# A change to a kernel

A Trainium2 kernel in raw Bass. Each change is traced through the code before it is run; then its result is given, and at the end why.

## The inputs

From the reference program:

~~~python
D_MODEL = 2048
BATCH = 1
SEQ = 512
DEPTH = 1
CHUNK = 64
HEAD_DIM = 64
EPS = 1e-5
A_Q_HEADS = 16
A_KV_HEADS = 4
A_GROUP = A_Q_HEADS // A_KV_HEADS
A_WINDOW = 128
A_PREV_CHUNKS = A_WINDOW // CHUNK - 1
A_WIDTH = A_Q_HEADS * HEAD_DIM
A_KV_WIDTH = A_KV_HEADS * HEAD_DIM
B_HEADS = 16
B_PREV_CHUNKS = 8
B_REL_CLIP = 256
B_WIDTH = B_HEADS * HEAD_DIM
IN_WIDTH = A_WIDTH + 2 * A_KV_WIDTH + 3 * B_WIDTH
D_FF = 4 * D_MODEL
NEG_INF = -1e30
kernel_name = "gated_chunk_hybrid_swa_relbias_encoder"
_drawn_inputs = setup_inputs
def setup_inputs(seed: int = 0) -> dict:
    key = jax.random.key(seed)
    ks = jax.random.split(key, 16)
    f32 = jnp.float32
    def w(k, shape, fan_in):
        return jax.random.normal(k, shape, f32) * (fan_in ** -0.5)
    return {
        "x": jax.random.normal(ks[0], (BATCH, SEQ, D_MODEL), f32),
        "norm_mix_g": 1.0 + 0.05 * jax.random.normal(ks[1], (DEPTH, D_MODEL), f32),
        "w_in": w(ks[2], (DEPTH, D_MODEL, IN_WIDTH), D_MODEL),
        "a_sinks": 0.5 * jax.random.normal(ks[3], (DEPTH, A_KV_HEADS, A_GROUP), f32),
        "b_rel_bias": 0.1 * jax.random.normal(ks[4], (DEPTH, B_HEADS, 2 * B_REL_CLIP + 1), f32),
        "w_branch_a": w(ks[5], (DEPTH, A_WIDTH, D_MODEL), A_WIDTH),
        "w_branch_b": w(ks[6], (DEPTH, B_WIDTH, D_MODEL), B_WIDTH),
        "w_gate": w(ks[7], (DEPTH, D_MODEL, 2 * D_MODEL), D_MODEL),
        "w_out": w(ks[8], (DEPTH, D_MODEL, D_MODEL), D_MODEL),
        "norm_mlp_g": 1.0 + 0.05 * jax.random.normal(ks[9], (DEPTH, D_MODEL), f32),
        "w_mlp_in": w(ks[10], (DEPTH, D_MODEL, D_FF), D_MODEL),
        "w_mlp_out": w(ks[11], (DEPTH, D_FF, D_MODEL), D_FF),
        "norm_final_g": 1.0 + 0.05 * jax.random.normal(ks[12], (D_MODEL,), f32),
    }
def setup_inputs(seed=0):
    import zlib
    import numpy as np
    out = dict(_drawn_inputs(seed))
    spreads = {}
    factors = {'norm_mix_g': 4.055, 'a_sinks': 52.776, 'b_rel_bias': 8.0, 'norm_mlp_g': 2.921}
    for name, (base, spread) in spreads.items():
        noise = np.random.default_rng([zlib.crc32(name.encode()), seed]).standard_normal(out[name].shape)
        drawn = base * np.exp(spread * noise) if base else spread * noise
        out[name] = __import__('jax').numpy.asarray(drawn.astype(out[name].dtype))
    for name, factor in factors.items():
        out[name] = (out[name] * factor).astype(out[name].dtype)
    return out
~~~

## The kernel

This version passes the check below. Parts that the changes do not touch are left out, as marked.

~~~python
from contextlib import ExitStack
import numpy as np
import concourse.bass as bass
from concourse import mybir
F32 = mybir.dt.float32
F32R = mybir.dt.float32r
ALU = mybir.AluOpType
ACT = mybir.ActivationFunctionType
AX = mybir.AxisListType
P = 128
D = 2048
SEQ = 512
CHUNK = 64
DH = 64
A_HEADS, A_KV, B_HEADS = 16, 4, 16
HEADS = A_HEADS + B_HEADS
# ... lines 17 to 22 left out
KB = D // P
TT = SEQ // P
CB = 256
KU = 4
QC = 512
LAND, SPLIT = 4, 2
KP = KB // 2
FORMS = 7
SUBS = D_FF // CB
UP_UNITS = 4 * SUBS
IN_TURN = ((0, 0), (0, 1), (1, 0), (1, 1), (0, 2), (0, 3), (1, 2), (1, 3))
# ... lines 34 to 39 stand in the diff
PIECES = 2 * FORMS
LAST_FORMS = (0, 1, 2, 3, 5, 4, 6)
RING, RAW_SLOTS, FORM_SLOTS = 4, 12, 10
# ... lines 43 to 46 left out
BLOCK_OF, SUM_OF = {0: 0, 3: 3, 5: 2}, {1: 0, 4: 1, 2: 2, 6: 3}
FORM_ORDER = (6, 1, 4, 0, 2, 3, 5)
FORMS_AT = {7: (6,), 8: (1,), 10: (4,), 11: (0,), 12: (2,), 13: (3, 5)}
ADDED = (None, (1, 1, 0), (0, 1, 1), (0, 0, 0), (1, 1, 1), (0, 1, 0), (1, 0, 0))
STRIP = 512
REL_ROW = 640
BLOCKS = ([("k", "a", 0), ("q", "a", 0), ("v", "a", 0), ("q", "a", 1), ("k", "b", 0), ("q", "a", 2),
# ... lines 54 to 59 left out
UNITS1 = KU * len(BLOCKS)
# ... lines 61 to 68 left out
def slot_of(mixer, g):
# ... lines 70 to 75 stand in the diff
    return 16 * sum(2 if summed_in_dram(k) else 1 for k in range(n % 3, n + 1, 3))
def form_places():
    now, spare, places = list(range(FORMS)), list(range(FORMS, FORM_SLOTS)), []
    for _ in range(CHUNKS):
# ... lines 80 to 101 left out
    return max(i for i in range(TT) if tiles[i][2] == tiles[t][2]) + 1
# ... lines 103 to 111 stand in the diff
    x_tiles = x[0].rearrange("(t p) d -> p t d", p=P)
    x_blocks = x_features.rearrange("(k p) s -> p k s", p=P)
# ... lines 114 to 116 left out
    win, wga, wba, wbb = rows(w_in), rows(w_gate), rows(w_branch_a), rows(w_branch_b)
    wout = rows(w_out)
    with ExitStack() as ctx:
        def sb(name, shape, dt=F32, into=ctx):
            return into.enter_context(nc.sbuf_tensor(name, shape, dt))
        def sem(name):
            return ctx.enter_context(nc.semaphore(name))
        bank = ctx.enter_context(nc.psum_tensor("bank", [P, 8, 512], F32))
# ... lines 125 to 130 left out
        gains = sb("gains", [P, 2, KB])
# ... lines 132 to 134 left out
        rms_row = sb("rms_row", [P, SEQ])
        mixers = ExitStack()
        landing = sb("landing", [P, LAND, 1024], F32, mixers)
        w_hi = sb("w_hi", [P, SPLIT, 1024], F32R, mixers)
        w_lo = sb("w_lo", [P, SPLIT, 1024], F32R, mixers)
        xn_hi = sb("xn_hi", [P, KB, SEQ], F32R, mixers)
        xn_lo = sb("xn_lo", [P, KB, SEQ], F32R, mixers)
# ... lines 142 to 158 left out
        row_sum = sb("row_sum", [P, TT], F32, first_phase)
# ... lines 160 to 168 stand in the diff
        up_lo1 = sb("up_lo1", [P, FORMS, CB], F32R, up_phase)
# ... lines 170 to 215 left out
        raw_forms = sb("raw_forms", [P, FORMS, 2, 4, CB], F32, down_sums)
# ... lines 217 to 222 stand in the diff
        form_hi = [(form_hi_a, form_hi_b)[k // 4][:, k % 4] for k in range(KP)]
# ... lines 224 to 232 left out
        feat = stream[:].rearrange("p (k s) -> p k s", k=KB)
        gate = side[:].rearrange("p (s m b n) -> p s m b n", s=2, m=2, b=2)
# ... lines 235 to 240 stand in the diff
        def v_part(s, part):
# ... lines 242 to 295 left out
        scaled_ready = sem("scaled_ready")
        unit_landed = [sem(f"unit_landed{s}") for s in range(LAND)]
        unit_hi = sem("unit_hi")
        unit_lo = sem("unit_lo")
        unit_used = sem("unit_used")
# ... lines 301 to 303 left out
        gate_ready = sem("gate_ready")
# ... lines 305 to 316 left out
        pv_done = sem("pv_done")
        att_lo = sem("att_lo")
# ... lines 319 to 324 stand in the diff
        merged_hi = sem("merged_hi")
# ... lines 326 to 360 left out
        dve_scaled = sem("dve_scaled")
# ... lines 362 to 370 stand in the diff
        SQUARED_X = 4 * 2
# ... lines 372 to 378 left out
        def up_products(s, j0, j1, step=1):
            group = bank[:, up_bank(s):up_bank(s) + 4, :].rearrange("p b (h n) -> p (b h) n", n=CB)
# ... lines 381 to 386 stand in the diff
        @block.sync
        def _(sp):
            def load(b, u, src, width):
                s = u % LAND
                if not (isinstance(b, int) and b == 0):
                    sp.wait_ge(unit_lo, 4 * b + (u - LAND + 1))
                dst = landing[:, s, :].rearrange("p (k n) -> p k n", n=width)
                sp.dma_start(dst, src).then_inc(unit_landed[s], 16)
            def load_block(b, w, col, units=4):
                for u in range(units):
                    load(b, u, w[:, KU * u:KU * (u + 1), bass.ds(col, CB)], CB)
# ... lines 398 to 414 left out
            for c, (kind, mixer, i) in enumerate(BLOCKS):
# ... lines 416 to 419 left out
                for u in range(KU):
# ... lines 421 to 443 left out
                        strip(1)
# ... lines 445 to 463 stand in the diff
                for f in range(4):
                    part = slice(32 * f, 32 * (f + 1))
                    cols = slice(c * CB + 64 * f, c * CB + 64 * (f + 1))
                    sp.dma_start(h_rows[:, cols].rearrange("(t j) e -> j t e", j=32),
# ... lines 468 to 473 stand in the diff
                        sp.dma_start(feat[:, 2 * c:2 * c + 2, :], x_turned[:, 2 * c:2 * c + 2, :])\
# ... lines 475 to 552 left out
            for t in range(TT):
                for scaled_half, half in ((act_scaled, t // 2), (dve_scaled, 1 - t // 2)):
# ... lines 555 to 558 left out
                    sp.dma_start(out_tiles[:, t, cols], x_tok[:, t, cols]).then_inc(stored, 16)
            sp.wait_ge(stored, 16 * 2 * TT)
        @block.scalar
        def _(act):
            def split(b, u):
# ... lines 564 to 570 stand in the diff
                elif i == 1:
# ... lines 572 to 574 left out
                nc.scalar.activation(xn_hi[:, i, :], feat[:, i, :], ACT.Copy,
                                     scale=gains[:, 0, i:i + 1]).then_inc(norm_hi, 1)
# ... lines 577 to 682 left out
            act.wait_ge(scores_done, HEADS)
            def outputs_hi(groups):
# ... lines 685 to 732 stand in the diff
                    for n in HELD_BY[kp]:
                        act.wait_ge(h_stored[n], 16 * 4)
# ... lines 735 to 742 stand in the diff
# ... lines 743 to 850 left out
        def _(dve):
            steps = [0]
            def step(ins):
                steps[0] += 1
                ins.then_inc(stat_step, 1)
# ... lines 856 to 864 stand in the diff
                step(nc.vector.tensor_reduce(total, squares[:, t0:t1, :], AX.X, ALU.add))
                nc.vector.tensor_scalar(v, total, 1.0 / D, EPS, ALU.mult, ALU.add).then_inc(var_ready, 1)
# ... lines 867 to 884 left out
            def by_token(blocks):
                return rms_row[:].unsqueeze(1).broadcast_to([P, blocks, SEQ])
# ... lines 887 to 1021 left out
            for n in range(2 * KU, UNITS1 + 1):
# ... lines 1023 to 1036 left out
                    scale_block(m // KU)
# ... lines 1038 to 1115 stand in the diff
                dve.wait_ge(unit_used, 4 * (B3 + n) + 4)
                h = feat[:, 2 * c:2 * c + 2, :]
                nc.vector.tensor_tensor(h, h, bank[:, out_pair(n):out_pair(n) + 2, :], ALU.add).then_inc(block_added, 1)
# ... lines 1119 to 1132 left out
            def form_sums(k0, k1, before):
                dve.wait_ge(block_raw, KB)
                dve.wait_ge(form_summed, before)
                def form(f):
                    return form_raw_b[:, k0:k1, f, :]
                nc.vector.tensor_tensor(form(1), form(7), form(6), ALU.subtract).then_inc(form_summed, 1)
                nc.vector.scalar_tensor_tensor(out=form(2), in0=form(4), scalar=-1.0, in1=form(6), op0=ALU.mult,
                                               op1=ALU.subtract).then_inc(form_summed, 1)
                dve.wait_ge(form_summed, before + 2)
                nc.vector.tensor_tensor(form(5), form(3), form(2), ALU.add).then_inc(form_summed, 1)
            def form_low(kp):
                dve.wait_ge(form_hi_done, kp + 1)
                nc.vector.tensor_tensor(form_lo[kp], form_raw[kp][:, 0:FORMS, :], form_hi[kp].bitcast(F32),
# ... lines 1146 to 1154 stand in the diff
                    if n > 0 and n < 7 and u == 2:
# ... lines 1156 to 1368 left out
        def _(pool):
# ... lines 1370 to 1385 left out
            def totals(m, part):
# ... lines 1387 to 1411 left out
                else:
# ... lines 1413 to 1419 stand in the diff
            def block_sum(c, f):
# ... lines 1421 to 1444 left out
        def _(pe):
            def product(dst, a_hi, a_lo, b_hi, b_lo, start, stop, **kw):
                nc.tensor.matmul(dst, a_hi, b_hi, start=start, stop=False, **kw)
                nc.tensor.matmul(dst, a_hi, b_lo, start=False, stop=False, **kw)
                return nc.tensor.matmul(dst, a_lo, b_hi, start=False, stop=stop, **kw)
# ... lines 1450 to 1454 left out
            def first_block():
                for u in range(KU):
# ... lines 1457 to 1463 left out
                    for k in range(KU):
                        i = KU * u + k
                        pe.wait_ge(norm_lo, i + 1)
                        if i == 1:
                            pe.wait_ge(unit_lo, 1)
                        for nb in range(2):
                            cols = slice(nb * P, (nb + 1) * P)
                            ins = product(bank[:, nb, :], wh[:, k, cols], wl[:, k, cols], xn_hi[:, i, :],
                                          xn_lo[:, i, :], i == 0, i == KB - 1)
# ... lines 1473 to 1481 stand in the diff
                        ins = product(bank[:, pair + nb, :], wh[:, k, cols], wl[:, k, cols],
                                      x_hi[:, k0 + k, :], x_lo[:, k0 + k, :],
                                      first and k == 0, last and k == KU - 1)
                ins.then_inc(unit_used, 1)
            def values(b, u, pair):
                pe.wait_ge(unit_lo, 4 * b + (u + 1))
# ... lines 1488 to 1551 left out
            for n in range(KU, UNITS1):
# ... lines 1553 to 1564 left out
                if n in SCORES_AT:
# ... lines 1566 to 1603 stand in the diff
                    if n == 0:
# ... lines 1605 to 1685 left out
def kernel(**inputs):
# ... lines 1687 to 1692 left out
    norm_gains = np.stack([inputs["norm_mix_g"].reshape(KB, P).T, mlp_gain], axis=1)
    x_turned = inputs["x"][0].T.reshape(8, 4, 2, 32, SEQ).transpose(1, 3, 0, 2, 4).reshape(P, KB, SEQ)
    w_out = inputs["w_out"].reshape(D, 8, 4, 2, 32).transpose(0, 1, 3, 2, 4).reshape(1, D, D)
    w_up = inputs["w_mlp_in"].reshape(2, 4, 4, 2, 32, D_FF).transpose(0, 1, 3, 2, 4, 5).reshape(2, 4, 2, P, SUBS, 2, P)
    up_units = np.stack([w_up[k, ..., n, :].transpose(3, 0, 2, 1, 4) for k, n in ((0, 1), (0, 0), (1, 0), (1, 1))],
# ... lines 1698 to 1708 stand in the diff
        args.append(nc.dram_tensor(f"in_{name}", a.shape, _mybir.dt.from_np(a.dtype), kind="ExternalInput").ap())
# ... lines 1710 to 1713 left out
~~~

## The check

Each version is built for the chip and then run in the instruction-level simulator with its race detector on. The run must end, and the outputs must be finite and agree with the reference within bounds. A version can fail by a data race, a semaphore race, a deadlock, NaN or inf, wrong values, a read of memory that it has not written, or a refusal by the build. The simulator fills memory that was never written with NaN and refuses most reads of bytes that still belong to an earlier tile.

## Change 1, to the kernel above

~~~diff
--- before.py
+++ after.py
@@ -34,6 +34,12 @@
 UP_ORDER = (list(IN_TURN) + [(s, v) for s in range(2, SUBS - 2) for v in range(4)]
             + [(SUBS - 2 + s, v) for s, v in IN_TURN])
 UP_END = len(IN_TURN)
+KEPT = 2
+GROUPS = 2 * (D // CB - KEPT)
+GATE_UNITS = 4 * GROUPS
+GATE_ORDER = (list(IN_TURN) + [(s, v) for s in range(2, GROUPS - 2) for v in range(4)]
+              + [(GROUPS - 2 + s, v) for s, v in IN_TURN])
+X_BATCHES = (range(0, 4), range(4, 6), range(6, 8))
 UP_FORM = (0, 3, 5, 1, 4, 2, 6)
 CHUNKS = SUBS // 4
 STEPS = 2 * CHUNKS
@@ -70,6 +76,10 @@
     return 1 if mixer == "a" else g % 2
 def up_place(s, v):
     return UP_ORDER.index((s, v))
+def gate_end(s):
+    return GATE_ORDER.index((s, 3))
+def x_batch(kp):
+    return next(b for b, kps in enumerate(X_BATCHES) if kp in kps)
 def summed_in_dram(n):
     return n < UP_END or n >= UP_UNITS - UP_END
 def up_landings(n):
@@ -103,9 +113,10 @@
 PV_BANK = 7
 PROBS = sum(n for _, n, _, _, _ in head_tiles(HEADS - 1))
 def build(nc, x, w_in, a_sinks, b_rel_bias, w_branch_a, w_branch_b, w_gate, w_out,
-          norm_final_g, x_features, norm_gains, identity_in, alibi_in, up_units, x_turned, up_ends, down_blocks, out):
+          norm_final_g, x_features, norm_gains, identity_in, alibi_in, up_units, x_turned, up_ends, down_blocks, gate_units, out):
     rel_rows = nc.dram_tensor("rel_rows", (B_HEADS, REL_ROW), F32, kind="Internal").ap()
     h_rows = nc.dram_tensor("h_rows", (SEQ, D), F32, kind="Internal").ap()
+    yb_rows = nc.dram_tensor("yb_rows", (D // CB - KEPT, P, 2, SEQ), F32, kind="Internal").ap()
     hidden_rows = nc.dram_tensor("hidden_rows", (CHUNKS, 4, P, 4, CB), F32, kind="Internal").ap()
     up_totals = nc.dram_tensor("up_totals", (2, 4, P, UP_END, CB), F32, kind="Internal").ap()
     down_totals = nc.dram_tensor("down_totals", (CHUNKS, 2, 4, P, 4, QC), F32, kind="Internal").ap()
@@ -160,9 +171,43 @@
         sink_exp = sb("sink_exp", [P, TT], F32, first_phase)
         row_inv = sb("row_inv", [P, TT], F32, first_phase)
         first_phase.close()
-        at_hi = sb("at_hi", [P, KB, SEQ], F32R, mixers)
-        at_lo = sb("at_lo", [P, KB, SEQ], F32R, mixers)
+        at_a_hi = sb("at_a_hi", [P, KB // 2, SEQ], F32R, mixers)
+        at_a_lo = sb("at_a_lo", [P, KB // 2, SEQ], F32R, mixers)
+        at_b_hi = sb("at_b_hi", [P, KB // 2, SEQ], F32R, mixers)
+        at_b_lo = sb("at_b_lo", [P, KB // 2, SEQ], F32R, mixers)
         mixers.close()
+        gate_phase = ExitStack()
+        gate_raw12 = sb("gate_raw12", [P, 2, 8, CB], F32, gate_phase)
+        gate_hi1 = sb("gate_hi1", [P, FORMS, CB], F32R, gate_phase)
+        gate_lo1 = sb("gate_lo1", [P, FORMS, CB], F32R, gate_phase)
+        gate_first = sb("gate_first", [P, 2, CB], F32, gate_phase)
+        x_raw_a = sb("x_raw_a", [P, 4, 8, CB], F32, gate_phase)
+        x_hi_a = sb("x_hi_a", [P, 4, FORMS, CB], F32R, gate_phase)
+        gate_hi0 = sb("gate_hi0", [P, FORMS, CB], F32R, gate_phase)
+        gate_lo0 = sb("gate_lo0", [P, FORMS, CB], F32R, gate_phase)
+        gate_mix = sb("gate_mix", [P, FORMS, CB], F32, gate_phase)
+        x_raw_b = sb("x_raw_b", [P, 2, 8, CB], F32, gate_phase)
+        x_hi_b = sb("x_hi_b", [P, 2, FORMS, CB], F32R, gate_phase)
+        sb("gate_pad_a", [P, CB], F32, gate_phase)
+        x_raw_c = sb("x_raw_c", [P, 2, 8, CB], F32, gate_phase)
+        x_hi_c = sb("x_hi_c", [P, 2, FORMS, CB], F32R, gate_phase)
+        sb("gate_pad_b", [P, 2, CB], F32, gate_phase)
+        gate_raw0 = sb("gate_raw0", [P, 8, CB], F32, gate_phase)
+        yb_back = sb("yb_back", [P, 2, SEQ], F32, gate_phase)
+        gate_phase.close()
+        x_lows = ExitStack()
+        sb("x_lows_pad_a", [P, 32 * CB], F32, x_lows)
+        x_lo_a = sb("x_lo_a", [P, 4, 8, CB], F32R, x_lows)
+        sb("x_lows_pad_b", [P, 49 * CB], F32, x_lows)
+        x_lo_b = sb("x_lo_b", [P, 2, 8, CB], F32R, x_lows)
+        sb("x_lows_pad_c", [P, 15 * CB], F32, x_lows)
+        x_lo_c = sb("x_lo_c", [P, 2, 8, CB], F32R, x_lows)
+        x_lows.close()
+        out_start = ExitStack()
+        sb("out_start_pad", [P, 176 * CB], F32, out_start)
+        w_start_hi = sb("w_start_hi", [P, 1024], F32R, out_start)
+        w_start_lo = sb("w_start_lo", [P, 1024], F32R, out_start)
+        out_start.close()
         up_phase = ExitStack()
         up_raw01 = sb("up_raw01", [P, 2, 8, CB], F32, up_phase)
         up_hi1 = sb("up_hi1", [P, FORMS, CB], F32R, up_phase)
@@ -217,6 +262,14 @@
         sb("down_sums_pad_c", [P, 20 * CB], F32, down_sums)
         raw_form9 = sb("raw_form9", [P, 2, 4, CB], F32, down_sums)
         down_sums.close()
+        at_hi, at_lo = (at_a_hi, at_b_hi), (at_a_lo, at_b_lo)
+        gate_raw = [gate_raw0[:], gate_raw12[:, 0], gate_raw12[:, 1]]
+        gate_hi, gate_lo = [gate_hi0[:], gate_hi1[:]], [gate_lo0[:], gate_lo1[:]]
+        x_raws, x_his, x_los = (x_raw_a, x_raw_b, x_raw_c), (x_hi_a, x_hi_b, x_hi_c), (x_lo_a, x_lo_b, x_lo_c)
+        x_raw = [x_raws[x_batch(k)][:, k - X_BATCHES[x_batch(k)][0]] for k in range(KP)]
+        x_hi = [x_his[x_batch(k)][:, k - X_BATCHES[x_batch(k)][0]] for k in range(KP)]
+        x_lo = [x_los[x_batch(k)][:, k - X_BATCHES[x_batch(k)][0], 0:FORMS] for k in range(KP)]
+        yb_stage = [yb_back[:], gate_mix[:, 0:4, :].rearrange("p (n h) c -> p n (h c)", n=2)]
         up_raw = [up_raw01[:, 0], up_raw01[:, 1], up_raw2[:]]
         up_hi, up_lo = [up_hi0[:], up_hi1[:]], [up_lo0[:], up_lo1[:]]
         form_raw = [(form_raw_a, form_raw_b)[k // 4][:, k % 4] for k in range(KP)]
@@ -235,6 +288,10 @@
         rms_diagonal = side[:, 3072:3584].rearrange("p (t n) -> p t n", t=TT)
         ones = side[:, 3584:3584 + P]
         scaled = side[:, 2048:4096].rearrange("p (b n) -> p b n", b=4)
+        gate_blocks = gate_mix[:, 0:4, :].rearrange("p (h n) c -> p h n c", h=2)
+        yb_blocks = yb_back[:].rearrange("p n (h c) -> p h n c", h=2)
+        def feat_blocks(nb):
+            return feat[:, 2 * nb:2 * nb + 2, :].rearrange("p n (h c) -> p h n c", h=2)
         rel_table = side[0:B_HEADS, D:D + REL_ROW]
         turned_block = [turned_ahead[:, n] for n in range(TURN_SLOTS)]
         turned_block += [mix[:, 0:4, :].rearrange("p b n -> p (b n)"), hidden_out[:].rearrange("p b n -> p (b n)")]
@@ -319,6 +376,24 @@
         att_ready = sem("att_ready")
         at_hi_done = sem("at_hi_done")
         at_lo_done = sem("at_lo_done")
+        ya_kept = sem("ya_kept")
+        yb_kept = sem("yb_kept")
+        yb_stored = [sem("yb_stored0"), sem("yb_stored1")]
+        yb_landed = sem("yb_landed")
+        x_form_landed = [sem(f"x_form_landed{k}") for k in range(3)]
+        x_form_raw = sem("x_form_raw")
+        x_form_summed = sem("x_form_summed")
+        x_form_hi = sem("x_form_hi")
+        x_form_lo = sem("x_form_lo")
+        gate_landed = [sem(f"gate_landed{k}") for k in range(3)]
+        gate_summed = sem("gate_summed")
+        gate_hi_done = sem("gate_hi_done")
+        gate_lo_done = sem("gate_lo_done")
+        gate_used = sem("gate_used")
+        gate_first_copied = sem("gate_first_copied")
+        gate_mixed = sem("gate_mixed")
+        gate_open = sem("gate_open")
+        gated = sem("gated")
         branch_a = sem("branch_a")
         branch_b = sem("branch_b")
         merged = sem("merged")
@@ -362,9 +437,8 @@
         stored = sem("stored")
         last_tile = sem("last_tile")
         B2 = UNITS1 // 4
-        LOOP2, PER2 = 3, 6
-        B2_END = B2 + LOOP2 * PER2
-        B3 = B2_END + 2
+        BRANCH_UNITS = 4 * (D // CB)
+        B3 = B2 + BRANCH_UNITS // 4
         B4 = B3 + 8
         N_BLOCKS1 = len(BLOCKS)
         NBR = D // CB
@@ -381,6 +455,10 @@
             return group[:, j0:j1:step, :]
         def down_bank(m, j):
             return (((6, 0)[m % 2]), 2, 4, (6, 0)[m % 2], 4, 2, 4)[j]
+        def split_place(b, u):
+            if b == B3 and u == 0:
+                return w_start_hi[:], w_start_lo[:]
+            return w_hi[:, u % SPLIT, :], w_lo[:, u % SPLIT, :]
         def raw_of(i):
             return down_raw[i % RAW_SLOTS].rearrange("p k n -> p (k n)")
         block = ctx.enter_context(nc.Block())
@@ -445,19 +523,53 @@
                     if n - 6 in SCORES_AT and SCORES_AT.index(n - 6) + 2 < HEADS:
                         strip(SCORES_AT.index(n - 6) + 2)
                     n += 1
-            def load_branches(b, nb):
-                for u in range(2):
-                    load(b, u, wba[:, KU * u:KU * (u + 1), bass.ds(nb * CB, CB)], CB)
-                for u in range(2):
-                    load(b, 2 + u, wbb[:, KU * u:KU * (u + 1), bass.ds(nb * CB, CB)], CB)
-            with sp.Fori(0, LOOP2) as i:
-                for j in range(2):
-                    b = i * PER2 + (B2 + 3 * j)
-                    load_branches(b, i * 2 + j)
-                    load_block(b + 1, wga, i * (2 * CB) + (2 + j) * CB)
-                    load_block(b + 2, wga, i * (2 * CB) + (D + (2 + j) * CB))
-            for j in range(2):
-                load_branches(B2_END + j, NBR - 2 + j)
+            def load_x_forms(batch):
+                kps = X_BATCHES[batch]
+                sp.wait_ge(unit_used, UNITS1 + (0, BRANCH_UNITS // 2, BRANCH_UNITS)[batch])
+                for kp in kps:
+                    for i in (kp, kp + KP):
+                        slots = slice(0, 8, 7) if i < KP else slice(3, 7, 3)
+                        sp.dma_start(x_raw[kp][:, slots, :], x_blocks[:, i, :].rearrange("p (h n) -> p h n", h=2))\
+                            .then_inc(x_form_landed[batch], 16)
+            def store_yb(nb):
+                sp.wait_ge(yb_kept, nb - KEPT + 1)
+                sp.dma_start(yb_rows[nb - KEPT], yb_stage[nb % 2]).then_inc(yb_stored[nb % 2], 16)
+            def load_yb(nb):
+                if nb == KEPT:
+                    sp.wait_ge(yb_stored[0], 16 * 3)
+                sp.wait_ge(merged, nb)
+                sp.dma_start(yb_back[:], yb_rows[nb - KEPT]).then_inc(yb_landed, 16)
+            def load_gate(n):
+                s, v = GATE_ORDER[n]
+                if n == 0:
+                    sp.wait_ge(att_ready, HEADS)
+                elif n < 3:
+                    sp.wait_ge(unit_lo, UNITS1 + BRANCH_UNITS - 4 + 2 * n)
+                else:
+                    sp.wait_ge(gate_lo_done, n - 2)
+                sp.dma_start(gate_raw[n % 3][:, 0:4, :].rearrange("p b n -> p (b n)"),
+                             gate_units[s % 2 * (D // CB) + KEPT + s // 2, v]).then_inc(gate_landed[n % 3], 16)
+            for w in range(BRANCH_UNITS):
+                src, nb = (wba, wbb)[w // 16], w % 16 // 2
+                load(B2 + w // 4, w % 4, src[:, KU * (w % 2):KU * (w % 2 + 1), nb * CB:(nb + 1) * CB], CB)
+                if w == 6:
+                    load_x_forms(0)
+                elif w == 20:
+                    load_gate(0)
+                elif w == 22:
+                    load_x_forms(1)
+                elif w in (27, 29, 31):
+                    store_yb((w - 23) // 2)
+            load_gate(1)
+            load_gate(2)
+            load_x_forms(2)
+            for n in range(3, GATE_UNITS):
+                load_gate(n)
+                if n in (3, 4, 5):
+                    store_yb(n + 2)
+                for s in range(1, GROUPS, 2):
+                    if n == min(gate_end(s) + 2, GATE_UNITS - 1):
+                        load_yb(KEPT + s // 2)
             def store_turned(n):
                 c = OUT_BLOCKS[n]
                 sp.wait_ge(block_turned, n + 1)
@@ -468,6 +580,8 @@
                                  turned_block[n][part].rearrange("p (t e) -> p t e", e=64)).then_inc(h_stored[n], 16)
             for n, c in enumerate(OUT_BLOCKS):
                 for u in range(KU):
+                    if n == 0 and u % 2 == 0:
+                        sp.wait_ge(gate_lo_done, GATE_UNITS - 1 + u // 2)
                     load(B3 + n, u, wout[:, KU * u:KU * (u + 1), c * CB:(c + 1) * CB], CB)
                     if u == 1:
                         sp.wait_ge(merged_lo, c + 1)
@@ -564,7 +678,12 @@
                 act.wait_ge(unit_landed[u % LAND], 16 * b + 16)
                 if not (isinstance(b, int) and 4 * b + u < SPLIT):
                     act.wait_ge(unit_used, 4 * b + (u - SPLIT + 1))
-                nc.scalar.activation(w_hi[:, u % SPLIT, :], landing[:, u % LAND, :], ACT.Copy).then_inc(unit_hi, 1)
+                if b == B3 and u == 0:
+                    act.wait_ge(gate_lo_done, GATE_UNITS - 2)
+                elif b == B3 and u == 1:
+                    act.wait_ge(gate_used, GATE_UNITS)
+                hi, _ = split_place(b, u)
+                nc.scalar.activation(hi, landing[:, u % LAND, :], ACT.Copy).then_inc(unit_hi, 1)
             def norm_block(i):
                 if i == 0:
                     act.wait_ge(x_start_landed, 16)
@@ -685,48 +804,85 @@
                 for g in groups:
                     if g == KB // 2 - 1:
                         act.wait_ge(att_ready, HEADS)
-                    nc.scalar.activation(at_hi[:, 2 * g:2 * g + 2, :], feat[:, 2 * g:2 * g + 2, :], ACT.Copy)\
+                    nc.scalar.activation(at_hi[g // 4][:, g % 4 * 2:g % 4 * 2 + 2, :], feat[:, 2 * g:2 * g + 2, :], ACT.Copy)\
                         .then_inc(at_hi_done, 1)
             outputs_hi(range(4))
             split(B2, 1)
             attended(HEADS - 1)
             outputs_hi(range(4, KB // 2))
             evacuate(N_BLOCKS1 - 1)
-            def gates(s, m, nb):
-                act.wait_ge(scaled_ready, 2 * nb + (m + 1 + N_BLOCKS1 - 4))
-                nc.scalar.activation(gate[:, s, m], gate[:, s, m], ACT.Sigmoid).then_inc(gate_ready, 1)
-            with act.Fori(0, LOOP2) as i:
-                for j in range(2):
-                    b = i * PER2 + (B2 + 3 * j)
-                    nb = i * 2 + j
-                    if j == 1:
-                        split(b, 0)
-                        split(b, 1)
-                        gates(0, 1, nb + 1)
-                    split(b, 2)
-                    split(b, 3)
-                    for u in range(4):
-                        split(b + 1, u)
-                    split(b + 2, 0)
-                    split(b + 2, 1)
-                    gates(j, 0, nb + 2)
-                    split(b + 2, 2)
-                    split(b + 2, 3)
-                split(i * PER2 + (B2 + PER2), 0)
-                split(i * PER2 + (B2 + PER2), 1)
-                gates(1, 1, i * 2 + 3)
+            def keep_branch(q):
+                m, nb = q // 8, q % 8
+                if nb < KEPT:
+                    return
+                act.wait_ge(unit_used, UNITS1 + 2 * q + 2)
+                bank_pair = bank[:, 2 * (nb % 2):2 * (nb % 2) + 2, :]
+                if m == 0:
+                    nc.scalar.activation(feat[:, 2 * nb:2 * nb + 2, :], bank_pair, ACT.Copy).then_inc(ya_kept, 1)
+                    return
+                if nb < 4:
+                    act.wait_ge(merged, KEPT)
+                else:
+                    act.wait_ge(yb_stored[nb % 2], 16 * (nb // 2 - 1))
+                nc.scalar.activation(yb_stage[nb % 2], bank_pair, ACT.Copy).then_inc(yb_kept, 1)
+            def x_form_high(kp):
+                act.wait_ge(x_form_summed, 4 * x_batch(kp) + 4)
+                nc.scalar.activation(x_hi[kp], x_raw[kp][:, 0:FORMS, :], ACT.Copy).then_inc(x_form_hi, 1)
+            def gate_high(n):
+                act.wait_ge(gate_summed, 3 * n + 3)
+                if n == 0:
+                    act.wait_ge(merged, KEPT)
+                elif n == 1:
+                    act.wait_ge(unit_used, UNITS1 + BRANCH_UNITS)
+                else:
+                    act.wait_ge(gate_used, n - 1)
+                nc.scalar.activation(gate_hi[n % 2], gate_raw[n % 3][:, 1:8, :], ACT.Copy).then_inc(gate_hi_done, 1)
+            def gate_first_product(s):
+                act.wait_ge(gate_used, gate_end(s) + 1)
+                if s >= 2:
+                    act.wait_ge(gate_mixed, 5 * (s - 2) + 1)
+                nc.scalar.activation(gate_first[:, s % 2, :], up_products(s, 0, 1)[:, 0, :], ACT.Copy)\
+                    .then_inc(gate_first_copied, 1)
+            def open_gate(s):
+                act.wait_ge(gate_mixed, 5 * s + 5)
+                nc.scalar.activation(gate_mix[:, 0:4, :], gate_mix[:, 0:4, :], ACT.Sigmoid).then_inc(gate_open, 1)
+            act.wait_ge(at_lo_done, KB // 2)
+            for w in range(2, BRANCH_UNITS):
+                split(B2 + w // 4, w % 4)
+                if w >= 3 and w % 2 == 1:
+                    keep_branch((w - 3) // 2)
+                if 12 <= w < 16:
+                    x_form_high(w - 12)
+                elif w in (26, 27):
+                    x_form_high(w - 22)
+            for n in range(GATE_UNITS):
+                gate_high(n)
+                if n == 1:
+                    keep_branch(15)
+                elif n in (2, 3):
+                    x_form_high(n + 4)
+                if n >= 4 and GATE_ORDER[n - 4][1] == 3:
+                    open_gate(GATE_ORDER[n - 4][0])
+                if n >= 2 and GATE_ORDER[n - 2][1] == 3:
+                    gate_first_product(GATE_ORDER[n - 2][0])
             def merged_part(nb):
                 act.wait_ge(merged, nb + 1)
                 nc.scalar.activation(xn_hi[:, 2 * nb:2 * nb + 2, :], feat[:, 2 * nb:2 * nb + 2, :], ACT.Copy)\
                     .then_inc(merged_hi, 1)
+            act.wait_ge(gate_used, GATE_UNITS - 4)
             merged_part(0)
-            split(B2_END, 2)
             merged_part(1)
-            split(B2_END, 3)
+            split(B3, 0)
             merged_part(2)
-            for u in range(4):
-                split(B2_END + 1, u)
-                merged_part(3 + u)
+            merged_part(3)
+            open_gate(GROUPS - 2)
+            gate_first_product(GROUPS - 1)
+            split(B3, 1)
+            merged_part(4)
+            merged_part(5)
+            open_gate(GROUPS - 1)
+            split(B3, 2)
+            merged_part(6)
             def form_high(kp):
                 act.wait_ge(form_summed, 4 if kp < 4 else 8 if kp < 6 else 12)
                 if kp < 4:
@@ -735,8 +891,9 @@
                 nc.scalar.activation(form_hi[kp], form_raw[kp][:, 0:FORMS, :], ACT.Copy).then_inc(form_hi_done, 1)
             for i in range(4):
                 for u in range(8):
-                    split(B3 + 2 * i + u // 4, u % 4)
-                    if i == 0 and u == 1:
+                    if i or u >= 3:
+                        split(B3 + 2 * i + u // 4, u % 4)
+                    if i == 0 and u == 2:
                         merged_part(NBR - 1)
                     if i == 3 and u >= 2 and u < 6:
                         form_high(u - 2)
@@ -856,9 +1013,8 @@
                 dve.wait_ge(stat_step, steps[0])
             def split(b, u):
                 dve.wait_ge(unit_hi, 4 * b + (u + 1))
-                s = u % SPLIT
-                nc.vector.tensor_tensor(w_lo[:, s, :], landing[:, u % LAND, :], w_hi[:, s, :].bitcast(F32),
-                                        ALU.subtract).then_inc(unit_lo, 1)
+                hi, lo = split_place(b, u)
+                nc.vector.tensor_tensor(lo, landing[:, u % LAND, :], hi.bitcast(F32), ALU.subtract).then_inc(unit_lo, 1)
             def inverse_rms(t0, t1, squares_count, roots_count):
                 dve.wait_ge(squared, squares_count)
                 total, v, root, r, a, c = (stat[:, k, t0:t1] for k in range(6))
@@ -1038,78 +1194,160 @@
                 if m % KU == 0:
                     block_lo(m // KU - 1)
             for g in range(KB // 2):
-                if g == 0:
-                    dve.wait_ge(pv_done, HEADS - 4)
                 if g == 2:
                     split(B2, 1)
-                    dve.wait_ge(pv_done, HEADS)
                 if g == 4:
                     attended(HEADS - 1)
                     scale_block(N_BLOCKS1 - 1)
                 dve.wait_ge(at_hi_done, g + 1)
-                nc.vector.tensor_tensor(at_lo[:, 2 * g:2 * g + 2, :], feat[:, 2 * g:2 * g + 2, :],
-                                        at_hi[:, 2 * g:2 * g + 2, :].bitcast(F32), ALU.subtract)\
+                blocks = slice(g % 4 * 2, g % 4 * 2 + 2)
+                nc.vector.tensor_tensor(at_lo[g // 4][:, blocks, :], feat[:, 2 * g:2 * g + 2, :],
+                                        at_hi[g // 4][:, blocks, :].bitcast(F32), ALU.subtract)\
                     .then_inc(at_lo_done, 1)
-            def scaled_a(b, s, nb):
-                dve.wait_ge(unit_used, 4 * b + 2)
+            def scaled_a(nb):
+                dve.wait_ge(unit_used, UNITS1 + 2 * nb + 2)
                 dve.wait_ge(gate_ready, 2 * nb + 2)
-                nc.vector.tensor_tensor(feat[:, bass.ds(2 * nb, 2), :], gate[:, s, 0], bank[:, 0:2, :], ALU.mult)\
-                    .then_inc(branch_a, 1)
-            def merge_b(b, s, nb):
-                dve.wait_ge(unit_used, 4 * b + 4)
-                nc.vector.tensor_tensor(gate[:, s, 1], gate[:, s, 1], bank[:, 2:4, :], ALU.mult)\
+                nc.vector.tensor_tensor(feat[:, 2 * nb:2 * nb + 2, :], gate[:, nb, 0],
+                                        bank[:, 2 * nb:2 * nb + 2, :], ALU.mult).then_inc(branch_a, 1)
+            def merge_b(nb):
+                dve.wait_ge(unit_used, UNITS1 + BRANCH_UNITS // 2 + 2 * nb + 2)
+                nc.vector.tensor_tensor(gate[:, nb, 1], gate[:, nb, 1], bank[:, 2 * nb:2 * nb + 2, :], ALU.mult)\
                     .then_inc(branch_b, 1)
                 dve.wait_ge(branch_a, nb + 1)
                 dve.wait_ge(branch_b, nb + 1)
-                nc.vector.tensor_tensor(feat[:, bass.ds(2 * nb, 2), :], feat[:, bass.ds(2 * nb, 2), :],
-                                        gate[:, s, 1], ALU.add).then_inc(merged, 1)
-            def gate_logits(b, s, m, nb):
-                dve.wait_ge(unit_used, 4 * b + 4)
-                dve.wait_ge(merged, nb - 1)
-                nc.vector.tensor_tensor(gate[:, s, m], bank[:, 2 * m:2 * m + 2, :], by_token(2), ALU.mult)\
-                    .then_inc(scaled_ready, 1)
-            with dve.Fori(0, LOOP2) as i:
-                for j in range(2):
-                    b = i * PER2 + (B2 + 3 * j)
-                    nb = i * 2 + j
-                    if j == 1:
-                        split(b, 0)
-                        split(b, 1)
-                        gate_logits(b - 1, 0, 1, nb + 1)
-                    split(b, 2)
-                    split(b, 3)
-                    scaled_a(b, j, nb)
-                    split(b + 1, 0)
-                    split(b + 1, 1)
-                    merge_b(b, j, nb)
-                    split(b + 1, 2)
-                    split(b + 1, 3)
-                    split(b + 2, 0)
-                    split(b + 2, 1)
-                    gate_logits(b + 1, j, 0, nb + 2)
-                    split(b + 2, 2)
-                    split(b + 2, 3)
-                split(i * PER2 + (B2 + PER2), 0)
-                split(i * PER2 + (B2 + PER2), 1)
-                gate_logits(i * PER2 + (B2 + PER2 - 1), 1, 1, i * 2 + 3)
+                nc.vector.tensor_tensor(feat[:, 2 * nb:2 * nb + 2, :], feat[:, 2 * nb:2 * nb + 2, :],
+                                        gate[:, nb, 1], ALU.add).then_inc(merged, 1)
+            def x_form_block(kp):
+                batch = x_batch(kp)
+                dve.wait_ge(x_form_landed[batch], 16 * 2 * len(X_BATCHES[batch]))
+                for i in (kp, kp + KP):
+                    slots = slice(0, 8, 7) if i < KP else slice(3, 7, 3)
+                    nc.vector.scalar_tensor_tensor(
+                        out=x_raw[kp][:, slots, :], in0=x_raw[kp][:, slots, :], scalar=gains[:, 0, i:i + 1],
+                        in1=rms_row[:].rearrange("p (h n) -> p h n", h=2), op0=ALU.mult, op1=ALU.mult)\
+                        .then_inc(x_form_raw, 1)
+            def x_form_sums(batch):
+                before = 4 * batch
+                dve.wait_ge(x_form_raw, 2 * (X_BATCHES[batch][-1] + 1))
+                def form(f):
+                    return x_raws[batch][:, :, f, :]
+                nc.vector.tensor_tensor(form(1), form(7), form(6), ALU.subtract).then_inc(x_form_summed, 1)
+                nc.vector.tensor_tensor(form(4), form(0), form(7), ALU.subtract).then_inc(x_form_summed, 1)
+                dve.wait_ge(x_form_summed, before + 1)
+                nc.vector.tensor_tensor(form(2), form(1), form(0), ALU.subtract).then_inc(x_form_summed, 1)
+                dve.wait_ge(x_form_summed, before + 3)
+                nc.vector.tensor_tensor(form(5), form(3), form(2), ALU.add).then_inc(x_form_summed, 1)
+            def x_form_low(kp):
+                dve.wait_ge(x_form_hi, kp + 1)
+                nc.vector.tensor_tensor(x_lo[kp], x_raw[kp][:, 0:FORMS, :], x_hi[kp].bitcast(F32),
+                                        ALU.subtract).then_inc(x_form_lo, 1)
+            def gate_sums(n):
+                dve.wait_ge(gate_landed[n % 3], 16 * (n // 3) + 16)
+                raw = gate_raw[n % 3]
+                nc.vector.tensor_tensor(raw[:, 4:6, :], raw[:, 1:4:2, :], raw[:, 0:1, :].broadcast_to([P, 2, CB]), ALU.add)\
+                    .then_inc(gate_summed, 1)
+                dve.wait_ge(gate_summed, 3 * n + 1)
+                nc.vector.tensor_tensor(raw[:, 6, :], raw[:, 4, :], raw[:, 3, :], ALU.add).then_inc(gate_summed, 1)
+                dve.wait_ge(gate_summed, 3 * n + 2)
+                nc.vector.tensor_tensor(raw[:, 7, :], raw[:, 6, :], raw[:, 2, :], ALU.add).then_inc(gate_summed, 1)
+            def gate_low(n):
+                dve.wait_ge(gate_hi_done, n + 1)
+                nc.vector.tensor_tensor(gate_lo[n % 2], gate_raw[n % 3][:, 1:8, :], gate_hi[n % 2].bitcast(F32),
+                                        ALU.subtract).then_inc(gate_lo_done, 1)
+            def mixed_gate(s):
+                done = 5 * s
+                dve.wait_ge(gate_used, gate_end(s) + 1)
+                dve.wait_ge(gate_first_copied, s + 1)
+                if s:
+                    dve.wait_ge(gated, s)
+                else:
+                    dve.wait_ge(yb_stored[1], 16 * 3)
+                q1 = gate_first[:, s % 2:s % 2 + 1, :].broadcast_to([P, 2, CB])
+                fifth, seventh = up_products(s, 3, 4), up_products(s, 4, 5)
+                nc.vector.tensor_tensor(gate_mix[:, 0:5:4, :], up_products(s, 1, 6, 4), q1, ALU.add)\
+                    .then_inc(gate_mixed, 1)
+                dve.wait_ge(gate_mixed, done + 1)
+                nc.vector.tensor_tensor(gate_mix[:, 5:6, :], fifth, gate_mix[:, 4:5, :], ALU.subtract)\
+                    .then_inc(gate_mixed, 1)
+                nc.vector.tensor_tensor(gate_mix[:, 6:7, :], seventh, gate_mix[:, 4:5, :], ALU.add)\
+                    .then_inc(gate_mixed, 1)
+                dve.wait_ge(gate_mixed, done + 3)
+                nc.vector.tensor_tensor(gate_mix[:, 1:3, :], up_products(s, 2, 7, 4), gate_mix[:, 5:7, :], ALU.add)\
+                    .then_inc(gate_mixed, 1)
+            def fourth_gate(s):
+                nc.vector.tensor_tensor(gate_mix[:, 3:4, :], up_products(s, 3, 4), gate_mix[:, 6:7, :], ALU.subtract)\
+                    .then_inc(gate_mixed, 1)
+            def through_gate(s):
+                nb = KEPT + s // 2
+                dve.wait_ge(gate_open, s + 1)
+                if s % 2 == 0:
+                    dve.wait_ge(ya_kept, nb - KEPT + 1)
+                    nc.vector.tensor_tensor(feat_blocks(nb), feat_blocks(nb), gate_blocks, ALU.mult).then_inc(gated, 1)
+                    return
+                dve.wait_ge(yb_landed, 16 * (nb - KEPT + 1))
+                nc.vector.tensor_tensor(gate_blocks, gate_blocks, yb_blocks, ALU.mult).then_inc(branch_b, 1)
+                dve.wait_ge(branch_b, nb + 1)
+                dve.wait_ge(gated, s)
+                nc.vector.tensor_tensor(feat_blocks(nb), feat_blocks(nb), gate_blocks, ALU.add)\
+                    .then_inc(merged, 1)
+                dve.wait_ge(merged, nb + 1)
+            for w in range(2, BRANCH_UNITS):
+                split(B2 + w // 4, w % 4)
+                if w in (3, 5):
+                    scaled_a((w - 3) // 2)
+                elif w in (19, 21):
+                    merge_b((w - 19) // 2)
+                if 8 <= w < 12:
+                    x_form_block(w - 8)
+                elif w == 12:
+                    x_form_sums(0)
+                elif 13 <= w < 17:
+                    x_form_low(w - 13)
+                elif w in (24, 25):
+                    x_form_block(w - 20)
+                elif w == 26:
+                    x_form_sums(1)
+                elif w in (27, 28):
+                    x_form_low(w - 23)
+                elif w == 30:
+                    gate_sums(0)
+            gate_sums(1)
+            for n in range(GATE_UNITS):
+                gate_low(n)
+                if n == 1:
+                    x_form_block(6)
+                    x_form_block(7)
+                    x_form_sums(2)
+                elif n in (3, 4):
+                    x_form_low(n + 3)
+                if n >= 4 and GATE_ORDER[n - 4][1] == 3:
+                    through_gate(GATE_ORDER[n - 4][0])
+                if n >= 2 and GATE_ORDER[n - 2][1] == 3:
+                    mixed_gate(GATE_ORDER[n - 2][0])
+                if n >= 3 and GATE_ORDER[n - 3][1] == 3:
+                    fourth_gate(GATE_ORDER[n - 3][0])
+                if n + 2 < GATE_UNITS:
+                    gate_sums(n + 2)
             def merged_part(nb):
                 dve.wait_ge(merged_hi, nb + 1)
                 nc.vector.tensor_tensor(xn_lo[:, 2 * nb:2 * nb + 2, :], feat[:, 2 * nb:2 * nb + 2, :],
                                         xn_hi[:, 2 * nb:2 * nb + 2, :].bitcast(F32), ALU.subtract)\
                     .then_inc(merged_lo, 1)
+            fourth_gate(GROUPS - 2)
             merged_part(0)
-            split(B2_END, 2)
             merged_part(1)
-            split(B2_END, 3)
-            scaled_a(B2_END, 0, NBR - 2)
+            split(B3, 0)
             merged_part(2)
-            for u in range(4):
-                split(B2_END + 1, u)
-                if u == 1:
-                    merge_b(B2_END, 0, NBR - 2)
-                if u == 3:
-                    scaled_a(B2_END + 1, 1, NBR - 1)
-                merged_part(3 + u)
+            merged_part(3)
+            through_gate(GROUPS - 2)
+            mixed_gate(GROUPS - 1)
+            fourth_gate(GROUPS - 1)
+            split(B3, 1)
+            merged_part(4)
+            merged_part(5)
+            split(B3, 2)
+            through_gate(GROUPS - 1)
+            merged_part(6)
             def residual(n):
                 c = OUT_BLOCKS[n]
                 dve.wait_ge(x2_landed[n], 16)
@@ -1146,9 +1384,9 @@
                                         ALU.subtract).then_inc(form_lo_done, 1)
             for n in range(8):
                 for u in range(KU):
-                    split(B3 + n, u)
-                    if n == 0 and u == 1:
-                        merge_b(B2_END + 1, 1, NBR - 1)
+                    if n or u == 3:
+                        split(B3 + n, u)
+                    if n == 0 and u == 2:
                         merged_part(NBR - 1)
                     if n > 0 and u == 1:
                         residual(n - 1)
@@ -1413,7 +1651,10 @@
                     pool.wait_ge(totals_copied, 16 * (4 * m + 4))
                     added(blocks[3], sums[3])
             for m in range(2 + STEPS):
-                pool.wait_ge(unit_used, 12 + 8 * m if m < 10 else 84 + 10 * (m - 9))
+                if m < 13:
+                    pool.wait_ge(unit_used, 12 + 8 * m if m < 10 else 84 + 10 * (m - 9))
+                else:
+                    pool.wait_ge(gate_used, (4, 14, 25, 36, 47)[m - 13])
                 for part in range(6):
                     totals(m, part)
             form_sums()
@@ -1473,9 +1714,9 @@
                     ins.then_inc(unit_used, 1)
             def features(b, u, pair, k0, first, last, x_hi, x_lo):
                 pe.wait_ge(unit_lo, 4 * b + (u + 1))
-                s = u % SPLIT
-                wh = w_hi[:, s, :].rearrange("p (k n) -> p k n", n=CB)
-                wl = w_lo[:, s, :].rearrange("p (k n) -> p k n", n=CB)
+                hi, lo = split_place(b, u)
+                wh = hi.rearrange("p (k n) -> p k n", n=CB)
+                wl = lo.rearrange("p (k n) -> p k n", n=CB)
                 for nb in range(2):
                     for k in range(KU):
                         cols = slice(nb * P, (nb + 1) * P)
@@ -1566,38 +1807,46 @@
                     scores(SCORES_AT.index(n))
                 if n in TURN_AT:
                     turn_probs(TURN_AT.index(n))
-            def branches(b, nb):
-                pe.wait_ge(scaled_ready, 2 * nb + (N_BLOCKS1 - 1))
-                for u in range(2):
-                    pe.wait_ge(at_lo_done, 2 * u + 2)
-                    features(b, u, 0, KU * u, u == 0, u == 1, at_hi, at_lo)
-                pe.wait_ge(scaled_ready, 2 * nb + N_BLOCKS1)
-                for u in range(2):
-                    pe.wait_ge(at_lo_done, 2 * u + 6)
-                    features(b, 2 + u, 2, KB // 2 + KU * u, u == 0, u == 1, at_hi, at_lo)
-            def gate_block(b, pair, left):
-                pe.wait_ge(branch_b if pair else branch_a, left)
-                for u in range(4):
-                    features(b, u, 2 * pair, KU * u, u == 0, u == 3, xn_hi, xn_lo)
-            with pe.Fori(0, LOOP2) as i:
-                for j in range(2):
-                    b = i * PER2 + (B2 + 3 * j)
-                    nb = i * 2 + j
-                    branches(b, nb)
-                    gate_block(b + 1, 0, nb + 1)
-                    gate_block(b + 2, 1, nb + 1)
-            branches(B2_END, NBR - 2)
-            pe.wait_ge(branch_a, NBR - 1)
-            for u in range(2):
-                features(B2_END + 1, u, 0, KU * u, u == 0, u == 1, at_hi, at_lo)
-            pe.wait_ge(branch_b, NBR - 1)
-            for u in range(2):
-                features(B2_END + 1, 2 + u, 2, KB // 2 + KU * u, u == 0, u == 1, at_hi, at_lo)
+            def branch(w):
+                m, nb, half = w // 16, w % 16 // 2, w % 2
+                pe.wait_ge(at_lo_done, 4 * m + 2 * half + 2)
+                if half == 0 and m == 0 and nb < KEPT:
+                    pe.wait_ge(scaled_ready, N_BLOCKS1 - 1 + nb)
+                elif half == 0 and nb < KEPT:
+                    pe.wait_ge(ya_kept, 5 + nb)
+                elif half == 0 and nb < 4:
+                    pe.wait_ge((branch_a, branch_b)[m], nb - 1)
+                elif half == 0:
+                    pe.wait_ge((ya_kept, yb_kept)[m], nb - 3)
+                features(B2 + w // 4, w % 4, 2 * (nb % 2), KU * half, half == 0, half == 1, at_hi[m], at_lo[m])
+            def gate_unit(n, s, v):
+                pe.wait_ge(gate_lo_done, n + 1)
+                if v == 0 and s == 0:
+                    pe.wait_ge(att_ready, HEADS)
+                elif v == 0 and s == 1:
+                    pe.wait_ge(yb_kept, 6)
+                elif v == 0:
+                    pe.wait_ge(gate_mixed, 5 * (s - 1))
+                for j in range(FORMS):
+                    for kk in range(2):
+                        kp = 2 * v + kk
+                        if s < 2 and j == 0:
+                            pe.wait_ge(x_form_lo, kp + 1)
+                        cols = slice(kk * P, (kk + 1) * P)
+                        ins = product(up_products(s, j, j + 1)[:, 0, :], gate_hi[n % 2][:, j, cols],
+                                      gate_lo[n % 2][:, j, cols], x_hi[kp][:, UP_FORM[j], :],
+                                      x_lo[kp][:, UP_FORM[j], :], kp == 0 and j % 2 == 0, kp == KP - 1,
+                                      skip_group_check=True)
+                ins.then_inc(gate_used, 1)
+            for w in range(BRANCH_UNITS):
+                branch(w)
+            for n, (s, v) in enumerate(GATE_ORDER):
+                gate_unit(n, s, v)
             for n in range(8):
                 if n == 0:
-                    pe.wait_ge(att_ready, HEADS)
+                    pe.wait_ge(gate_mixed, 5 * (GROUPS - 1))
                 elif n == 2:
-                    pe.wait_ge(branch_b, NBR)
+                    pe.wait_ge(gate_mixed, 5 * GROUPS)
                 elif n >= 4:
                     pe.wait_ge(block_added, n - 3)
                 for u in range(KU):
@@ -1698,11 +1947,14 @@
                         axis=3).reshape(SUBS, 4, P, 4 * CB)
     up_ends = np.stack([np.stack([up_units[s, v].reshape(P, 4, CB)[:, (1, 0, 3, 2)] for s, v in part], axis=2)
                         .transpose(1, 0, 2, 3) for part in (UP_ORDER[:UP_END], UP_ORDER[-UP_END:])])
+    w_gates = inputs["w_gate"].reshape(2, 4, 2, P, 2 * D // CB, 2, P)
+    gate_units = np.stack([w_gates[k, ..., n, :].transpose(3, 0, 2, 1, 4) for k, n in ((0, 1), (0, 0), (1, 0), (1, 1))],
+                          axis=3).reshape(2 * D // CB, 4, P, 4 * CB)
     w_down = inputs["w_mlp_out"].reshape(CHUNKS, 4, 2, P, 2, 2, QC)
     down_blocks = np.stack([w_down[:, :, k, :, n].transpose(0, 3, 2, 1, 4) for k, n in ((0, 0), (0, 1), (1, 1), (1, 0))],
                            axis=2)
     others = {"x_features": inputs["x"][0].T, "norm_gains": norm_gains, "identity": np.eye(P, dtype=np.float32), "alibi": alibi_strips(),
-              "up_units": up_units, "x_turned": x_turned, "w_out": w_out, "up_ends": up_ends, "down_blocks": down_blocks}
+              "up_units": up_units, "x_turned": x_turned, "w_out": w_out, "up_ends": up_ends, "down_blocks": down_blocks, "gate_units": gate_units}
     for name in [*_INS, *(name for name in others if name not in _INS)]:
         a = np.ascontiguousarray(others[name] if name in others else inputs[name])
         arrays[f"in_{name}"] = a
~~~

### Trace

1. The hunks in order, without judgement.
 - Constants: KEPT, GROUPS, GATE_UNITS, GATE_ORDER, X_BATCHES, and helpers `gate_end`, `x_batch`.
 - New input `gate_units`; new DRAM tensor `yb_rows`.
 - SBUF: `at_hi/at_lo` split into a and b halves; `gate_phase`, `x_lows`, `out_start` stacks; views for raw, hi and lo forms, `yb_stage`, `gate_blocks`, `feat_blocks`.
 - New semaphores, among them `ya_kept`, `yb_kept`, `gate_mixed`, `gate_open`, `gated`; B3 becomes B2 + 8; `split_place` added.
 - Sync queue: branch loads, x forms, gate loads, stores and loads of yb.
 - ScalarE: `keep_branch`, `x_form_high`, `gate_high`, `gate_first_product`, `open_gate`, new merge tail.
 - VectorE: branches, x forms, `gate_sums`, `mixed_gate`, `fourth_gate`, `through_gate`, new tail.
 - Pool: waits on `gate_used`. TensorE: `branch`, `gate_unit`, out waits. Host: `gate_units` array.

2. Constants by number. CB = 256, so D // CB = 8 and GROUPS = 2 * (8 - 2) = 12, GATE_UNITS = 48. GATE_ORDER has 8 + 8 * 4 + 8 = 48 entries. `gate_end` gives 5 for s = 0, 7 for s = 1, 11 for s = 2, 15 for s = 3, 39 for s = 9, 45 for s = 10, 47 for s = 11. The lists agree in length.

3. Is the branch loop over 32 units consistent in its bank reuse? `branch(w)` writes pair `2 * (nb % 2)`. For m = 0, nb = 2 and 3 it waits for `branch_a` 1 and 2, which `scaled_a(0)` and `scaled_a(1)` give at w = 3 and 5. For nb = 4 it waits `ya_kept` 1, the copy of nb = 2. For m = 1, nb = 0 and 1 wait `ya_kept` 5 and 6, the copies of nb = 6 and 7. For m = 1, nb = 2 waits `branch_b` 1, from `merge_b(0)` at w = 19. For nb = 7 it waits `yb_kept` 4, the copy of nb = 5 in the same banks. Each reuse is preceded by its reader's completion.

4. Can the yb staging stall? `store_yb` runs at w = 27, 29, 31 with nb = 2, 3, 4, then at gate n = 3, 4, 5 with nb = 5, 6, 7. `keep_branch(15)` is nb = 7 and waits `yb_stored[1]` for 16 * 2, the stores of nb = 3 and 5. The store of nb = 5 stands after `load_gate(3)`, which needs `gate_lo_done` 1. ScalarE issues `gate_high(0)` before `keep_branch(15)`, and VectorE then issues `gate_low(0)`. The chain moves, so no cycle arises here.

5. Do the first gate units get operands? `gate_unit` for s = 0 waits `x_form_lo` up to 8 at v = 3 (index 5). VectorE issues `x_form_low(6)` and `x_form_low(7)` at n = 3 and 4; ScalarE issues their highs at n = 2 and 3. `gate_high(5)` needs `gate_used` 4, whose units (0,0), (0,1), (1,0), (1,1) need only `x_form_lo` 4. Unit 2, s = 1, needs `yb_kept` 6, which step 4 shows arriving. These close.

6. The VectorE gate loop by hand. In trip n it issues `gate_low(n)`, then `through_gate` for the group ended at n - 4, then `mixed_gate` for n - 2, then `fourth_gate` for n - 3, then `gate_sums(n + 2)`.
 - n = 7: `mixed_gate(0)`. With s = 0 it waits `yb_stored[1]` 48 (nb = 3, 5, 7), which the sync queue supplies. Adds 4 to `gate_mixed`.
 - n = 8: `fourth_gate(0)`, `gate_mixed` = 5.
 - n = 9: `through_gate(0)`. ScalarE's `open_gate(0)` stands at its own n = 9 and needs `gate_mixed` 5. The even branch runs `.then_inc(gated, 1)` and returns: `gated` = 1. Then `mixed_gate(1)` waits `gated` 1, met.
 - n = 10: `fourth_gate(1)`, `gate_mixed` = 10.
 - n = 11: `through_gate(1)`, nb = 2. It waits `yb_landed` 16, loaded at sync n = min(7 + 2, 47) = 9, whose waits are `merged` 2 and `yb_stored[0]` 48. It adds to `branch_b`, waits `branch_b` 3 and `gated` 1, and adds to `merged`: 3.

7. What does the odd branch add to `gated`? Its two instructions carry `.then_inc(branch_b, 1)` and `.then_inc(merged, 1)`. Neither touches `gated`. The semaphore is created by this diff, and its only increment is the one in `if s % 2 == 0`. After `through_gate(1)`, `gated` is still 1.

8. Next trip of interest: n = 13, because GATE_ORDER[11] = (2, 3). `through_gate` is not called at n = 13, since GATE_ORDER[9] = (2, 1). `mixed_gate(2)` runs `if s: dve.wait_ge(gated, s)`, that is, a wait for 2. The next increment of `gated` is in `through_gate(2)`, due at n = 15 on the same VectorE stream, behind this wait. The Trainium skill, on PSUM, gives the VectorE queue as strict FIFO, so that increment cannot pass the wait. No other engine increments `gated`. The wait is never met.

9. Could the count be made good elsewhere? The target is s, counting both parities, while the semaphore counts even groups only: before `mixed_gate(2)` one group is counted against two wanted. The odd branch's own `wait_ge(gated, s)` would want 3 at s = 3 with at most 2 available, so it shows the same mismatch. `merged` and `branch_b` advance correctly but are not what is waited for.

10. How far do the other engines go? With VectorE held at n = 13, `gate_low(14)` and `gate_sums(15)` are not issued. TensorE runs through unit 13 and stops at `gate_unit` index 14 on `gate_lo_done` 15. ScalarE reaches `open_gate(2)` in trip 15 or earlier waits, and the sync queue stops on `gate_lo_done`. None of these can release VectorE, so every engine that takes part waits for ever.

11. Remaining places. PSUM reads pair at most one PSUM tensor with an SBUF tensor: `gate_mix` and `gate_first` are SBUF, and `fourth_gate` reads one bank slice. `load_gate(n)` reuses its slot only after `gate_lo_done` n - 2. The pool tuple has five entries for m = 13 to 17, with 2 + STEPS = 18. The SBUF overlays of `gate_phase` with earlier buffers depend on declarations left out, so a race there cannot be settled from the printed lines.

12. Forecast. The wait for `gated` 2 in `mixed_gate(2)` is unsatisfiable on every schedule. Nothing traced before it fails; an overlay race earlier is only possible. The run is expected to stop in a deadlock, with VectorE on that wait.

Verdict before the run: it deadlocks (chance of passing: 3 in 100).

### Result

The version deadlocked.

~~~text
DeadlockException: Deadlock detected!
simulate(): machine quiescent with 52 timeline(s) still parked — deadlock:
  core 0 I-14807: parked on SemWait { wait: SyncWait { sync_type: semaphore, id: 178, ant_name: Some("gate_lo_done"), wait_mode: sem_ge_imm, wait_value: Some(15), wait_reg: None }, receive_overhead_ns: 29 }
  core 0 I-
~~~

## Trying a fix

Steps 7 to 9 found the fault. The parked wait for `gate_lo_done` 15 is TensorE's at gate unit 14, held because `mixed_gate(2)` wants `gated` 2. Both waits must count even groups only; after odd ones `merged` already orders `gate_mix`.

~~~diff
--- before.py
+++ after.py
@@ -1260,5 +1260,5 @@
                 dve.wait_ge(gate_first_copied, s + 1)
                 if s:
-                    dve.wait_ge(gated, s)
+                    dve.wait_ge(gated, (s + 1) // 2)
                 else:
                     dve.wait_ge(yb_stored[1], 16 * 3)
@@ -1288,5 +1288,5 @@
                 nc.vector.tensor_tensor(gate_blocks, gate_blocks, yb_blocks, ALU.mult).then_inc(branch_b, 1)
                 dve.wait_ge(branch_b, nb + 1)
-                dve.wait_ge(gated, s)
+                dve.wait_ge(gated, (s + 1) // 2)
                 nc.vector.tensor_tensor(feat_blocks(nb), feat_blocks(nb), gate_blocks, ALU.add)\
                     .then_inc(merged, 1)
~~~

Groups 1 to 11 now want 1, 1, 2, 2 up to 6, which the six even groups supply in time. Before an even group's mix, the last wait on `merged` in `through_gate` covers the odd group's reads, so no race is added. The later trips and the tail also close by count. The remaining risk is a fault hidden until now, such as a race over the overlays of left-out declarations or a wrong form in the gate products. Chance of passing: 85 in 100.

The patched version passed the check.

The run confirms that both thresholds can be met and shows no race at the reuse of `gate_mix`; the patched version was not run on a chip. This cures the fault and gives up nothing. The hunks were not tested apart. The cause says the parked wait "is TensorE's", but the message names no engine: `load_gate(17)` on the sync queue also wants `gate_lo_done` 15. The run met no further fault; the left-out lines cannot be judged from this page.

## Why change 1 failed

The rule that decides is in the code: a wait's threshold must not exceed what can be supplied without passing that wait. The only increment of `gated` is on VectorE itself, so that queue must issue enough of them before each wait. A chip would hang too (not run), since the PSUM page of the Trainium skill calls VectorE's queue strict FIFO.

Before the change, the thresholds and the increments had the same unit. `merge_b` waited for `branch_a` and `branch_b` at `nb + 1`, and each was raised once per `nb`; `scaled_ready` rose for each gate block.

The trace in hindsight. Steps 7 and 8 decided it, and they hold. Step 10 put TensorE's stop at `gate_lo_done` 15, which agrees with the message.

Step 10 left ScalarE's place open. By the code it parks in trip 15 on `gate_high(15)`, which needs `gate_summed` 48, while `gate_sums(14)` brings it to 45; `open_gate(2)` stands behind that.

Step 9's second mismatch, the wait for 3 at s = 3, is real but was not reached; the patched version has it corrected. Step 11 left the SBUF overlays open because declarations are not printed. The passing run met no race there in the simulator, which settles nothing about the chip.

To carry over. When a new semaphore is raised on only one branch of a helper, tabulate its value per call and compare each wait's threshold with what can be supplied without passing that wait. Where the waiting engine alone raises the semaphore, that is what the earlier instructions on its own in-order queue supply.
